# A change to a kernel

A Trainium2 kernel in raw Bass. Each change is traced through the code before it is run; then its result is given, and at the end why.

## The inputs

From the reference program:

~~~python
D_MODEL = 1024
BATCH = 1
SEQ = 1024
DEPTH = 2
N_EVEN = (DEPTH + 1) // 2
N_ODD = DEPTH // 2
POOL_WIDTH = D_MODEL // 2
POOL_WINDOWS = (2, 4, 8, 16)
POOL_GROUPS = len(POOL_WINDOWS)
POOL_GROUP_DIM = POOL_WIDTH // POOL_GROUPS
DIFF_WIDTH = D_MODEL // 2
DIFF_HEAD_DIM = 64
DIFF_HEADS = DIFF_WIDTH // (2 * DIFF_HEAD_DIM)
EVEN_INNER = POOL_WIDTH + DIFF_WIDTH
EVEN_IN_COLS = POOL_WIDTH + 3 * DIFF_WIDTH + EVEN_INNER
EVEN_SPLITS = (POOL_WIDTH, POOL_WIDTH + DIFF_WIDTH, POOL_WIDTH + 2 * DIFF_WIDTH, POOL_WIDTH + 3 * DIFF_WIDTH)
ATTN_BLOCK = 128
RET_HEADS = 8
RET_KEY_DIM = D_MODEL // RET_HEADS
RET_VAL_DIM = D_MODEL // RET_HEADS
RET_QK = RET_HEADS * RET_KEY_DIM
RET_INNER = RET_HEADS * RET_VAL_DIM
RET_IN_COLS = 2 * RET_QK + 2 * RET_INNER
RET_SPLITS = (RET_QK, 2 * RET_QK, 2 * RET_QK + RET_INNER)
RET_CHUNK = 128
EPS = 1e-6
kernel_name = "hybrid_pool_diffattn_retention_gated"
_drawn_inputs = setup_inputs
def setup_inputs(seed: int = 0) -> dict:
    key = jax.random.key(seed)
    ks = jax.random.split(key, 24)
    f32 = jnp.float32
    nrm = lambda k, shape, scale: jax.random.normal(k, shape, f32) * scale
    E, O = N_EVEN, N_ODD
    return {
        "x": jax.random.normal(ks[0], (BATCH, SEQ, D_MODEL), f32),
        "even_ln": 1.0 + nrm(ks[1], (E, D_MODEL), 0.05),
        "even_w_in": nrm(ks[2], (E, D_MODEL, EVEN_IN_COLS), D_MODEL ** -0.5),
        "even_pool_w": nrm(ks[3], (E, POOL_GROUPS, POOL_GROUP_DIM, POOL_GROUP_DIM), POOL_GROUP_DIM ** -0.5),
        "even_pool_scale": 1.0 + nrm(ks[4], (E, POOL_WIDTH), 0.1),
        "even_q_gain": 1.0 + nrm(ks[5], (E, DIFF_HEAD_DIM), 0.05),
        "even_k_gain": 1.0 + nrm(ks[6], (E, DIFF_HEAD_DIM), 0.05),
        "even_lam_q1": nrm(ks[7], (E, DIFF_HEAD_DIM), 0.1),
        "even_lam_k1": nrm(ks[8], (E, DIFF_HEAD_DIM), 0.1),
        "even_lam_q2": nrm(ks[9], (E, DIFF_HEAD_DIM), 0.1),
        "even_lam_k2": nrm(ks[10], (E, DIFF_HEAD_DIM), 0.1),
        "even_head_gain": 1.0 + nrm(ks[11], (E, 2 * DIFF_HEAD_DIM), 0.05),
        "even_w_out": nrm(ks[12], (E, EVEN_INNER, D_MODEL), EVEN_INNER ** -0.5),
        "odd_ln": 1.0 + nrm(ks[13], (O, D_MODEL), 0.05),
        "odd_w_in": nrm(ks[14], (O, D_MODEL, RET_IN_COLS), D_MODEL ** -0.5),
        "odd_norm_g": 1.0 + nrm(ks[15], (O, RET_INNER), 0.05),
        "odd_norm_b": nrm(ks[16], (O, RET_INNER), 0.02),
        "odd_w_out": nrm(ks[17], (O, RET_INNER, D_MODEL), RET_INNER ** -0.5),
    }
def setup_inputs(seed=0):
    import zlib
    import numpy as np
    out = dict(_drawn_inputs(seed))
    spreads = {}
    factors = {'even_q_gain': 3.042,
     'even_k_gain': 2.947,
     'even_lam_k1': 33.104,
     'even_lam_q2': 8.0,
     'even_lam_k2': 31.451,
     'even_head_gain': 2.743,
     'odd_norm_b': 6.076,
     'even_lam_q1': 8.0,
     'odd_norm_g': 2.935}
    for name, (base, spread) in spreads.items():
        noise = np.random.default_rng([zlib.crc32(name.encode()), seed]).standard_normal(out[name].shape)
        drawn = base * np.exp(spread * noise) if base else spread * noise
        out[name] = __import__('jax').numpy.asarray(drawn.astype(out[name].dtype))
    for name, factor in factors.items():
        out[name] = (out[name] * factor).astype(out[name].dtype)
    return out
~~~

## The kernel

This version passes the check below. Parts that the changes do not touch are left out, as marked.

~~~python
import concourse.bass as bass
from concourse import mybir
from contextlib import ExitStack
from functools import partial
import math
D = 1024
SEQ = 1024
P = 128
KT = D // P
NB = SEQ // P
HALF = 512
AH = 4
PG = 4
RH = 8
EPS = 1e-6
LAM_INIT = 0.8 - 0.6 * math.exp(0.0)
NEG = -1e30
OUT0 = 4 * AH + 2 * PG
IN1 = OUT0 + D // P
OUT1 = IN1 + 4 * RH
TILES = OUT1 + D // P
PHASE_TILE = (0, OUT0, IN1, OUT1)
K_ORDER = ([*range(KT)], [4, 5, 6, 7, 3, 2, 1, 0], [*range(KT)], [*range(KT)])
COLS = dict(g0=(0, 8), g1=(8, 8), pool_scale=(16, 4), q_gain=(20, 1), k_gain=(21, 1), head_gain=(22, 1),
            norm_g=(23, 8), norm_b=(31, 8), lam=(39, 256))
N_COLS = 295
CONST = dict(ident=(0, 128), causal=(128, 128), zeta=(256, 8), xi=(264, 8), decay=(272, 8),
             undecay=(280, 8), maps=(288, 2), ones=(290, 1), inv_count=(291, 64))
N_CONST = 355
WARM_UP = 4
Z_LAG = 3
def retention_tile(h, b):
    if h < Z_LAG:
        return 2 * IN1 + 6 * h + b - 2 if b >= 2 else None
    if h < RH:
        return 2 * IN1 + 6 * Z_LAG + 8 * (h - Z_LAG) + b
    return 2 * IN1 + 6 * Z_LAG + 8 * (RH - Z_LAG) + b if b < 2 * Z_LAG else None
def score_parts(b):
    keys = P * (b + 1)
    return [(c, min(HALF, keys - c)) for c in range(0, keys, HALF)]
def turn_parts(b):
    return [(k, min(4, b + 1 - k)) for k in range(0, b + 1, 4)]
def block_before(a, b, lag):
    n = NB * a + b - lag
    return (n // NB, n % NB) if 0 <= n < AH * NB else None
def numbered(keys):
    keys = list(keys)
    assert len(set(keys)) == len(keys)
    return {k: i + 1 for i, k in enumerate(keys)}
SCORES = numbered(("score", a, b, m, i) for a in range(AH) for b in range(NB) for m in range(2)
                  for i in range(len(score_parts(b))))
BLOCKS = numbered((a, b) for a in range(AH) for b in range(NB))
def turn_steps():
    for h in range(AH + 1):
        for b in range(NB):
            if block_before(h - 1, b, 1):
                a1, b1 = block_before(h - 1, b, 1)
                for i in range(len(turn_parts(b1))):
                    yield ("probs", a1, b1, i)
            if h == 0 and b == 3:
                yield ("stat", 0)
            if h == 0 and b == 4:
                yield from [("rms", 0, 0), ("rms", 0, 1)]
            if h >= 1 and b == 1:
                yield from [("v", h - 1, 0), ("v", h - 1, 1)]
            if b == 2 and h >= 2:
                yield from [("headout", h - 2, 0), ("headout", h - 2, 1)]
            if h < AH:
                if b == (4 if h else 5):
                    yield ("qstat", h)
                if b == 5:
                    yield ("kstat", h)
                if b == 6:
                    yield from [("qnorm", h, 0), ("qnorm", h, 1)]
                if b == 7:
                    yield from [("knorm", h, 0), ("knorm", h, 1)]
            if h == AH and b >= 3 and b % 2:
                yield from [("pool", (b - 3) // 2, 0), ("pool", (b - 3) // 2, 1)]
    for i in range(len(turn_parts(NB - 1))):
        yield ("probs", AH - 1, NB - 1, i)
    yield from [("pool", PG - 1, 0), ("pool", PG - 1, 1)]
    yield from [("headout", AH - 1, 0), ("headout", AH - 1, 1)]
    for h in range(RH + 1):
        for b in range(NB):
            if h == 0 and b == 4:
                yield ("stat", 1)
            if h == 0 and b == 5:
                yield from [("rms", 1, 0), ("rms", 1, 1)]
            if h >= 1 and b == 5:
                yield from [("ry", h - 1, 0), ("ry", h - 1, 1)]
            if b == 6 and h < RH:
                yield from [("rk", h, 0), ("rk", h, 1)]
            if b == 7 and h < RH:
                yield from [("rv", h, 0), ("rv", h, 1)]
TURN = numbered(turn_steps())
POWERS = numbered(
# ... lines 97 to 100 left out
WIDE = numbered([("zeros",), ("stat", 0)] + [(c, h) for h in range(AH) for c in "qk"] + [("stat", 1)])
GATES = numbered([("head", a) for a in range(AH)] + [("pool", i, f) for i in range(PG) for f in range(2)]
                 + [("ret", a) for a in range(RH - 1)] + [("ret", RH - 1, 0), ("ret", RH - 1, 1)])
RET_STEPS = ("scores0", "scores1", "add0", "add1", "out0", "out1")
def ret_step(a, name):
    return len(RET_STEPS) * a + RET_STEPS.index(name) + 1
def build_trunk(nc, xT, w_stream, cols_in, const_in, dist_in, pool_w_in, x1T, outT):
    fp32, f32r = mybir.dt.float32, mybir.dt.float32r
    ACT, ALU, AX = mybir.ActivationFunctionType, mybir.AluOpType, mybir.AxisListType
    with ExitStack() as ctx:
        def sb(name, shape, dt=fp32):
            return ctx.enter_context(nc.sbuf_tensor(name, shape, dt))
        def sem(name):
            return ctx.enter_context(nc.semaphore(name))
        x_hi = sb("x_hi", [P, KT, SEQ], f32r)
        x_lo = sb("x_lo", [P, KT, SEQ], f32r)
        state = sb("state", [P, KT, SEQ])
# ... lines 118 to 125 left out
        rms_sq = sb("rms_sq", [P, NB])
        squares = sb("squares", [P, SEQ])
        wide = sb("wide", [P, NB, P])
        qT = sb("qT", [P, 2, SEQ])
        kT = sb("kT", [P, 2, SEQ])
        vT = sb("vT", [P, SEQ])
        v = sb("v", [P, NB, P])
        alibi = sb("alibi", [P, SEQ])
# ... lines 134 to 158 left out
        def col(name, i=0, n=1):
            at, _ = COLS[name]
            return cols[:, at + i:at + i + n]
        def con(name, i=0, n=1):
            at, _ = CONST[name]
            return const[:, at + i:at + i + n]
        ident, causal = con("ident", 0, P), con("causal", 0, P)
        def chunks(ap):
            return ap.rearrange("p (n d) -> p n d", n=NB)
        r_qT, r_kT, r_v = qT[:, 0, :], kT[:, 0, :], v
        k_hat, r_state = chunks(probs[:, 0, 0, :]), chunks(probs[:, 0, 1, :])
        masked, y = chunks(probs[:, 1, 0, :]), chunks(probs[:, 1, 1, :])
        z_now = head_norm[:, :, :].rearrange("p n d -> p (n d)")
        z_last = head_out[:, :, :].rearrange("p n d -> p (n d)")
        residual = probs[:, 1].rearrange("p m (i s) -> p (m i) s", s=HALF)
        square_ring = probs[:, 0].rearrange("p m (i s) -> p (m i) s", s=HALF)
        u_raw, window_sum = (qT[:, 0, :], vT), (kT[:, 0, :], squares)
        pooled = head_norm[:, :, :].rearrange("p n d -> p (n d)")
        pool_gate = (qT[:, 0, :], vT)
        bank = [ctx.enter_context(nc.psum_tensor(f"bank{i}", [P, HALF], fp32)) for i in range(8)]
        ps_proj, ps_turn, ps_score, ps_out = bank[0:2], bank[2:4], bank[4:7], bank[7]
        ps_ret = dict(scores0=bank[4], scores1=bank[5], add0=bank[6], add1=bank[7], out0=bank[4], out1=bank[5])
# ... lines 181 to 202 left out
        s_first = sem("s_first")
# ... lines 204 to 206 left out
        s_exps = sem("s_exps")
        s_link = sem("s_link")
        s_sqh = sem("s_sqh")
        s_score = sem("s_score")
        s_biased = sem("s_biased")
        s_max = sem("s_max")
        s_exp = sem("s_exp")
# ... lines 214 to 217 left out
        s_pool = sem("s_pool")
# ... lines 219 to 223 left out
        def z_buffer(h, b):
            return z_last if b in (2, 3) else z_now
        def placed(t, f):
            return s_placed[f], t + 1
        def turned(key):
            n = TURN[key] - 1
            return s_turned[n % 2], n // 2 + 1
        def ready(phase, k, f):
            if phase == 0:
                return s_x[k][f], 16
            if phase == 1:
                return turned(("headout", k - PG, f)) if k >= PG else (s_mix0, 2 * (PG - 1 - k) + f + 1)
            if phase == 2:
                return placed(OUT0 + k, f)
            return s_mix, 2 * k + f + 1
        def half(f):
            return slice(f * HALF, (f + 1) * HALF)
        def tok(n):
            return slice(n * P, (n + 1) * P)
        block = ctx.enter_context(nc.Block())
        @block.sync
        def _(sp):
# ... lines 246 to 248 left out
            def load_weights(t):
                if t >= 2:
                    sp.wait_ge(s_wlo, t - 1)
                sp.dma_start(w_raw[:, t % 2], w_stream[t]).then_inc(s_raw[t % 2], 16)
# ... lines 253 to 258 left out
            for t in range(2, TILES + 4):
                if t < TILES:
                    load_weights(t)
                for layer, first, source in ((0, OUT0, xT_v), (1, OUT1, x1_v)):
# ... lines 263 to 274 left out
                    if 0 <= e < KT:
                        for f in range(2):
                            sp.wait_ge(*placed(first + e, f))
                            if layer:
                                sp.dma_start(out_v[:, e, half(f)], state[:, e, half(f)]).then_inc(s_out, 16)
                            else:
                                sp.dma_start(x1_v[:, e, half(f)], state[:, e, half(f)]).then_inc(s_x1, 16)
            sp.wait_ge(s_out, 16 * 2 * KT)
        @block.gpsimd
        def _(pool):
            nc.gpsimd.memset(minus_half[:], -0.5).then_inc(s_half, 1)
            pool.wait_ge(s_half, 1)
            def argument(key):
                if key[0] in ("head", "group"):
                    return s_powin, key[1] + 1 + (AH if key[0] == "group" else 0)
                return turned(key if key[0] == "stat" else (key[0] + "stat", key[1]))
            levels = [0]
            def windows(i):
                pool.wait_ge(*placed(OUT0 - 2 * PG + i, 1))
                if i:
                    pool.wait_ge(s_pool, i)
                for j in range(PG - i):
                    total, into, shift = window_sum[(j - 1) % 2] if j else u_raw[i % 2], window_sum[j % 2], 1 << j
                    nc.gpsimd.tensor_copy(into[:, 0:shift], total[:, 0:shift])
                    nc.gpsimd.tensor_tensor(into[:, shift:], total[:, shift:], total[:, 0:SEQ - shift],
                                            ALU.add).then_inc(s_level, 1)
                    levels[0] += 1
                    pool.wait_ge(s_level, levels[0])
            for key, i in POWERS.items():
                n = 16 if key[0] in ("q", "k") else NB
                pool.wait_ge(*argument(key))
                nc.gpsimd.tensor_tensor(pow_out[:, i % 2, 0:n], pow_in[:, 0:n], minus_half[:, 0:n],
                                        ALU.pow).then_inc(s_pow, 1)
# ... lines 308 to 311 left out
        def _(pe):
            def project(n, *steps):
                t, f = n // 2, n % 2
                if f == 0:
# ... lines 316 to 332 left out
            def turn_bank(key):
                n = TURN[key] - 1
                if n >= 2:
                    pe.wait_ge(s_turned[n % 2], n // 2)
                return ps_turn[n % 2]
            def turn4(key, source, *after):
                if after:
                    pe.wait_ge(*after)
                into = turn_bank(key)
                for i in range(4):
                    last = nc.tensor.transpose(into[:, tok(i)], source(i), ident)
                last.then_inc(s_turn, 1)
            def both_halves(name, *rest, source, after):
                return [partial(turn4, (name, *rest, f), lambda i, f=f: source(4 * f + i), *after) for f in range(2)]
            def turn_wide(name, *rest, column):
                return both_halves(name, *rest, source=lambda i: wide[:, i, :], after=(s_wide, WIDE[column]))
            def token_stats(layer):
                pe.wait_ge(s_acc, 2 * KT * (layer + 1))
                into = turn_bank(("stat", layer))
                for n in range(NB):
                    last = nc.tensor.matmul(into[:, n:n + 1], squares[:, tok(n)], con("ones"), start=True, stop=True)
                last.then_inc(s_turn, 1)
            def head_stats(name, h, squared):
                pe.wait_ge(s_sqh, squared)
                into = turn_bank((name, h))
                for n in range(NB):
                    last = nc.tensor.matmul(into[:, 2 * n:2 * n + 2], squares[:, tok(n)], con("maps", 0, 2),
                                            start=True, stop=True)
                last.then_inc(s_turn, 1)
            def scores(a, b):
                if b == 0:
                    pe.wait_ge(*turned(("knorm", a, 1)))
                for m in range(2):
                    rows = slice(64 * m, 64 * m + 64)
                    for i, (c, n) in enumerate(score_parts(b)):
                        step = SCORES["score", a, b, m, i]
                        if step > 3:
                            pe.wait_ge(s_biased, step - 3)
                        nc.tensor.matmul(ps_score[(step - 1) % 3][:, 0:n], qT[rows, a % 2, tok(b)],
                                         kT[rows, a % 2, c:c + n], start=True, stop=True).then_inc(s_score, 1)
            def turn_probs_part(a, b, i, k0, n):
                pe.wait_ge(s_comb, BLOCKS[a, b])
                into = turn_bank(("probs", a, b, i))
                for j in range(n):
                    last = nc.tensor.transpose(into[:, tok(j)], probs[:, b % 2, 0, tok(k0 + j)], ident)
                last.then_inc(s_turn, 1)
            def turn_probs(a, b):
                return [partial(turn_probs_part, a, b, i, k0, n) for i, (k0, n) in enumerate(turn_parts(b))]
            def values(a, b):
                if b == 0:
                    pe.wait_ge(*turned(("v", a, 0)))
                    pe.wait_ge(*turned(("v", a, 1)))
                pe.wait_ge(*turned(("probs", a, b, len(turn_parts(b)) - 1)))
                if BLOCKS[a, b] > 1:
                    pe.wait_ge(s_kept, BLOCKS[a, b] - 1)
                for k in range(b + 1):
                    last = nc.tensor.matmul(ps_out[:, 0:P], probsT[:, k, :], v[:, k, :],
                                            start=(k == 0), stop=(k == b))
                last.then_inc(s_av, 1)
            def turn_head_output(a):
                return both_halves("headout", a, source=lambda i: head_norm[:, i, :], after=(s_hnorm, a + 1))
            def pool_product(i, f):
                pe.wait_ge(s_pool, i + 1)
                nc.tensor.matmul(turn_bank(("pool", i, f))[:], pool_w[:, PG - 1 - i, :],
                                 pooled[:, half(f)], start=True, stop=True).then_inc(s_turn, 1)
            pe.wait_ge(s_wide, 1)
            for _ in range(WARM_UP):
                nc.tensor.matmul(ps_score[0][:], wide[:, 0, :], wide[:, 0:4, :], start=True, stop=True)
            for h in range(AH + 1):
                for b in range(NB):
                    if h == 0 and b == 2:
                        pe.wait_ge(s_small, 48)
                    if h >= 1 and b:
                        scores(h - 1, b)
                    if block_before(h - 1, b, 2):
                        values(*block_before(h - 1, b, 2))
                    steps = []
                    if h >= 1 and not b:
                        steps += [partial(scores, h - 1, b)]
                    if block_before(h - 1, b, 1):
                        steps += turn_probs(*block_before(h - 1, b, 1))
                    if h == 0 and b == 3:
                        steps += [partial(token_stats, 0)]
                    if h == 0 and b == 4:
                        steps += turn_wide("rms", 0, column=("stat", 0))
                    if h >= 1 and b == 1:
                        steps += both_halves("v", h - 1, source=lambda i: vT[:, tok(i)],
                                             after=placed(4 * h - 2, 1) if h >= 2 else (s_first, 3))
                    if h >= 2 and b == 2:
                        steps += turn_head_output(h - 2)
                    if h < AH and b == (4 if h else 5):
# ... lines 424 to 446 left out
            def outputs(a):
                for g in range(2):
                    pe.wait_ge(s_mask, 2 * a + g + 1)
                    pe.wait_ge(s_state, 2 * a + g + 1)
                    for n in range(4 * g, 4 * g + 4):
                        into = ps_ret[f"out{g}"][:, tok(n % 4)]
                        last = nc.tensor.matmul(into, masked[:, n, :], r_v[:, n, :], start=True, stop=(n == 0))
                        if n:
                            last = nc.tensor.matmul(into, r_qT[:, tok(n)], r_state[:, n - 1, :],
                                                    start=False, stop=True)
                    last.then_inc(s_ret, 1)
# ... lines 458 to 503 left out
        def _(act):
# ... lines 505 to 507 left out
            def weights_hi(t):
                if t < TILES:
                    act.wait_ge(s_raw[t % 2], 16 * (t // 2 + 1))
                    if t >= 2:
                        act.wait_ge(s_proj, 2 * (t - 1))
                    nc.scalar.copy(w_hi[:, t % 2], w_raw[:, t % 2]).then_inc(s_whi, 1)
            def split_hi(phase, f, tiles=range(KT)):
                if phase:
                    act.wait_ge(s_proj, 2 * PHASE_TILE[phase] - 1 + f)
                for i in tiles:
                    k = K_ORDER[phase][i]
                    act.wait_ge(*ready(phase, k, f))
                    if phase in (0, 2):
                        nc.scalar.activation(x_hi[:, k, half(f)], state[:, k, half(f)], ACT.Identity,
                                             scale=col("g0" if phase == 0 else "g1", k)).then_inc(s_xhi, 1)
                    else:
                        nc.scalar.copy(x_hi[:, k, half(f)], state[:, k, half(f)]).then_inc(s_xhi, 1)
            def token_square(n, layer, k, f):
                act.wait_ge(*ready(2 * layer, k, f))
                if n >= 4:
                    act.wait_ge(s_acc, n - 3)
                if n == 2 * KT:
                    act.wait_ge(s_turn, TURN["probs", AH - 1, NB - 2, 1])
                nc.scalar.activation(square_ring[:, n % 4, :], state[:, k, half(f)], ACT.Square).then_inc(s_sq, 1)
            def from_turn(key, n):
                act.wait_ge(s_turn, TURN[key])
                return ps_turn[(TURN[key] - 1) % 2][:, 0:n]
            def copy_turned(key, out):
                nc.scalar.copy(out, from_turn(key, out.free_size())).then_inc(turned(key)[0], 1)
            def scale_pooled(i):
                g = PG - 1 - i
                for f in range(2):
                    key = ("pool", i, f)
                    nc.scalar.activation(state[:, g, half(f)], from_turn(key, HALF), ACT.Identity,
                                         scale=col("pool_scale", g)).then_inc(turned(key)[0], 1)
            def copy_probs(a, b):
                if BLOCKS[a, b] > 1:
                    act.wait_ge(s_av, BLOCKS[a, b] - 1)
                for i, (k0, n) in enumerate(turn_parts(b)):
                    copy_turned(("probs", a, b, i), probsT[:, k0:k0 + n, :])
            def keep_values(a, b):
                act.wait_ge(s_av, BLOCKS[a, b])
                if b == 0:
                    if a >= 1:
                        act.wait_ge(s_hnorm, a)
                act.wait_ge(s_kept, BLOCKS[a, b] - 1) if BLOCKS[a, b] > 1 else None
                nc.scalar.activation(junk_act[:], ps_out[:, 0:P], ACT.Square, accum_out=head_sq[:, a % 2, b:b + 1])
                nc.scalar.copy(head_out[:, b, :], ps_out[:, 0:P]).then_inc(s_kept, 1)
            act.wait_ge(s_half, 1)
            nc.scalar.activation(junk_act[:, 0:16], minus_half[:], ACT.Identity)
# ... lines 558 to 561 left out
            for h in range(AH + 1):
                a = h - 1
                for b in range(NB):
                    if h >= 1 and b == 0:
                        act.wait_ge(*placed(4 * a + 3, 1))
                        nc.scalar.activation(state[:, PG + a, :], state[:, PG + a, :], ACT.Silu).then_inc(s_gate, 1)
                    if h >= 1:
                        act.wait_ge(s_max, BLOCKS[a, b])
                        for m in range(2):
                            here = probs[:, b % 2, m, 0:P * (b + 1)]
                            last = nc.scalar.activation(
                                here, here, ACT.Exp, bias=neg_max[:, b % 2, m:m + 1],
                                accum_out=row_sum1[:, b % 2:b % 2 + 1] if m else row_sum0[:, a % 2, b:b + 1])
                        last.then_inc(s_exp, 1)
                        if block_before(a, b, 2):
                            keep_values(*block_before(a, b, 2))
                    if b % 2 == 0:
                        weights_hi(4 * h + b // 2 + 1)
                    if h == 0 and b in (0, 2):
                        for n in range(4) if b == 0 else range(4, 2 * KT):
# ... lines 582 to 588 left out
                    if h < AH and b in ((3, 4) if h else (4, 5)):
                        i = b - 3 if h else b - 4
                        act.wait_ge(*placed(4 * h + i, 1) if h else (s_first, i + 1))
                        act.wait_ge(s_turn, TURN[("qstat", h) if i else ("kstat", h - 1) if h else ("stat", 0)])
                        nc.scalar.activation(squares[:], (kT if i else qT)[:, h % 2, :],
                                             ACT.Square).then_inc(s_sqh, 1)
                    if block_before(a, b, 1):
                        copy_probs(*block_before(a, b, 1))
                    if h == AH and b >= 3 and b % 2:
                        scale_pooled((b - 3) // 2)
                    if h >= 1 and b == 1:
                        if h >= 2:
                            act.wait_ge(s_av, BLOCKS[h - 2, NB - 1])
                        for f in range(2):
                            copy_turned(("v", a, f), v[:, 4 * f:4 * f + 4, :])
            for j in range(2 * PG):
                if j % 2 == 0:
                    weights_hi(OUT0 - PG + j // 2 + 1)
                if j < 2:
# ... lines 608 to 612 left out
                if j == 2 * PG - 1:
                    split_hi(1, 0)
                act.wait_ge(*placed(OUT0 - PG + j // 2, j % 2))
                gate = pool_gate[j // 2 % 2][:, half(j % 2)]
                nc.scalar.activation(gate, gate, ACT.Silu).then_inc(s_gate, 1)
# ... lines 618 to 677 left out
        def _(dve):
            links = [0]
            def link(ins):
                links[0] += 1
                ins.then_inc(s_link, 1)
                dve.wait_ge(s_link, links[0])
            def weights_lo(t):
                if t < TILES:
                    dve.wait_ge(s_whi, t + 1)
                    nc.vector.tensor_tensor(w_lo[:, t % 2], w_raw[:, t % 2], w_hi[:, t % 2].bitcast(fp32),
                                            ALU.subtract).then_inc(s_wlo, 1)
            def split_lo(phase, f, tiles=range(KT)):
                for i in tiles:
                    k = K_ORDER[phase][i]
                    dve.wait_ge(s_xhi, 2 * KT * phase + KT * f + i + 1)
                    x, hi, lo = state[:, k, half(f)], x_hi[:, k, half(f)].bitcast(fp32), x_lo[:, k, half(f)]
                    if phase in (0, 2):
                        nc.vector.scalar_tensor_tensor(lo, x, col("g0" if phase == 0 else "g1", k), hi,
                                                       ALU.mult, ALU.subtract).then_inc(s_xlo, 1)
                    else:
                        nc.vector.tensor_tensor(lo, x, hi, ALU.subtract).then_inc(s_xlo, 1)
            def add_square(n, k, f):
                dve.wait_ge(s_sq, n + 1)
                total, sq = squares[:, half(f)], square_ring[:, n % 4, :]
                if k == 0:
                    nc.vector.tensor_copy(total, sq).then_inc(s_acc, 1)
                else:
                    dve.wait_ge(s_acc, n)
                    nc.vector.tensor_tensor(total, total, sq, ALU.add).then_inc(s_acc, 1)
            def from_turn(key, n=HALF):
                dve.wait_ge(s_turn, TURN[key])
                return ps_turn[(TURN[key] - 1) % 2][:, 0:n]
            def pow_of(key, n):
                dve.wait_ge(s_pow, POWERS[key])
                return pow_out[:, POWERS[key] % 2, 0:n]
            def pow_slot(key, n):
                if POWERS[key] > 1:
                    dve.wait_ge(s_pow, POWERS[key] - 1)
                return pow_in[:, 0:n]
            def times_rms(n, out):
                dve.wait_ge(s_proj, n + 1)
                nc.vector.tensor_tensor(out, ps_proj[n % 2][:], rms[:, half(n % 2)], ALU.mult).then_inc(s_placed[n % 2], 1)
            def token_stats(layer):
                key = ("stat", layer)
                nc.vector.tensor_scalar(pow_slot(key, NB), from_turn(key, NB), 1.0 / D, EPS, ALU.mult,
                                        ALU.add).then_inc(turned(key)[0], 1)
                r = pow_of(key, NB)
                nc.vector.tensor_copy(rms_col[:], r)
                nc.vector.tensor_tensor(rms_sq[:], r, r, ALU.mult)
                if layer:
                    dve.wait_ge(s_turn, TURN["knorm", AH - 1, 1])
                nc.vector.tensor_copy(wide[:], r.unsqueeze(2).to_broadcast([P, NB, P])).then_inc(s_wide, 1)
            def head_stats(name, key):
                nc.vector.tensor_scalar(pow_slot(key, 16), from_turn(name, 16), 1.0 / 64, EPS, ALU.mult,
                                        ALU.add).then_inc(turned(name)[0], 1)
            def head_wide(key, used):
                dve.wait_ge(s_turn, TURN[used])
                nc.vector.tensor_copy(wide[:].rearrange("p n (m c) -> p (n m) c", m=2),
                                      pow_of(key, 16).unsqueeze(2).to_broadcast([P, 16, 64])).then_inc(s_wide, 1)
            def normalise(name, h, x, gain):
                for f in range(2):
                    key = (name, h, f)
                    here = x[:, h % 2, half(f)]
                    nc.vector.scalar_tensor_tensor(here, here, gain, from_turn(key), ALU.mult,
                                                   ALU.mult).then_inc(turned(key)[0], 1)
            def biased_scores(a, b):
                if b == 0:
                    if a:
                        dve.wait_ge(s_biased, SCORES["score", a - 1, NB - 1, 1, 1])
                    link(nc.vector.tensor_scalar(alibi[:], alibi[:], 0.25, None, ALU.mult))
                parts = score_parts(b)
                now = BLOCKS[a, b]
                if now > 2:
                    ab, bb = (a, b - 2) if b >= 2 else (a - 1, b + NB - 2)
                    dve.wait_ge(s_turn, TURN["probs", ab, bb, len(turn_parts(bb)) - 1])
                    dve.wait_ge(s_comb, now - 2)
                for m in range(2):
                    for i, (c, n) in enumerate(parts):
                        step = SCORES["score", a, b, m, i]
                        dve.wait_ge(s_score, step)
                        at = SEQ - P - P * b + c
                        nc.vector.tensor_tensor_reduce(
                            out=probs[:, b % 2, m, c:c + n], in0=ps_score[(step - 1) % 3][:, 0:n],
                            in1=alibi[:, at:at + n], scale=1.0, scalar=-3.0e38, op0=ALU.add, op1=ALU.max,
                            accum_out=row_max[:, b % 2, m, i:i + 1]).then_inc(s_biased, 1)
                dve.wait_ge(s_biased, step)
                nc.vector.tensor_reduce(neg_max[:, b % 2, :], row_max[:, b % 2, :, 0:len(parts)], axis=AX.X,
                                        op=ALU.max, negate=True).then_inc(s_max, 1)
            def combine(a, b):
                dve.wait_ge(s_exp, BLOCKS[a, b])
                s = b % 2
                link(nc.vector.reciprocal(ratio[:, s, 0:1], row_sum1[:, s:s + 1]))
                link(nc.vector.scalar_tensor_tensor(ratio[:, s, 1:2], row_sum0[:, a % 2, b:b + 1], ratio[:, s, 0:1],
                                                    neg_lam[:], ALU.mult, ALU.mult))
                keys = P * (b + 1)
                nc.vector.scalar_tensor_tensor(probs[:, s, 0, 0:keys], probs[:, s, 1, 0:keys], ratio[:, s, 1:2],
                                               probs[:, s, 0, 0:keys], ALU.mult, ALU.add).then_inc(s_comb, 1)
            def head_power(a):
                dve.wait_ge(s_kept, BLOCKS[a, NB - 1])
                total = row_sum0[:, a % 2, :]
                link(nc.vector.scalar_tensor_tensor(tiny[:, 0:NB], total, EPS, total, ALU.mult, ALU.mult))
                nc.vector.scalar_tensor_tensor(pow_slot(("head", a), NB), head_sq[:, a % 2, :], 1.0 / P, tiny[:, 0:NB],
                                               ALU.mult, ALU.add).then_inc(s_powin, 1)
            def head_normalise(a):
                f = pow_of(("head", a), NB)
                if a:
                    dve.wait_ge(s_turn, TURN[("pool", PG - 1, 1) if a == AH - 1 else ("headout", a - 1, 1)])
                nc.vector.tensor_tensor(head_norm[:], head_out[:], f.unsqueeze(2).to_broadcast([P, NB, P]),
                                        ALU.mult).then_inc(s_hnorm, 1)
            def head_gate(a):
                dve.wait_ge(s_gate, GATES["head", a])
                for f in range(2):
                    key, gate = ("headout", a, f), state[:, PG + a, half(f)]
                    nc.vector.scalar_tensor_tensor(gate, from_turn(key), head_gain[:], gate, ALU.mult,
                                                   ALU.mult).then_inc(turned(key)[0], 1)
            def pool_group(i):
                g = PG - 1 - i
                dve.wait_ge(s_level, sum(range(PG - i, PG + 1)))
                u, total, out, few = u_raw[i % 2], window_sum[g % 2], pooled, 16
                dve.wait_ge(s_turn, TURN[("pool", i - 1, 1) if i else ("headout", AH - 2, 1)])
                nc.vector.scalar_tensor_tensor(out[:, few:], total[:, few:], 1.0 / (2 << g), u[:, few:],
                                               ALU.mult, ALU.subtract)
                link(nc.vector.tensor_tensor(tiny[:], total[:, 0:few], con("inv_count", few * g, few), ALU.mult))
                nc.vector.tensor_tensor(out[:, 0:few], tiny[:], u[:, 0:few], ALU.subtract).then_inc(s_pool, 1)
                dve.wait_ge(s_pool, i + 1)
            def gate_pooled(i, f):
                dve.wait_ge(s_gate, GATES["pool", i, f])
                dve.wait_ge(*turned(("pool", i, f)))
                x = state[:, PG - 1 - i, half(f)]
                nc.vector.tensor_tensor(x, x, pool_gate[i % 2][:, half(f)], ALU.mult).then_inc(s_mix0, 1)
                dve.wait_ge(s_mix0, 2 * i + f + 1)
            def gate_output(i, b):
                dve.wait_ge(s_gate, GATES["ret", i])
                dve.wait_ge(*turned(("ry", i, 1)))
                for f in range(2):
                    x = state[:, i, half(f)]
                    nc.vector.tensor_tensor(x, x, z_buffer(RH, b)[:, half(f)], ALU.mult).then_inc(s_mix, 1)
            def gate_last(f):
                dve.wait_ge(s_gate, GATES["ret", RH - 1, f])
                dve.wait_ge(*turned(("ry", RH - 1, f)))
                x = state[:, RH - 1, half(f)]
                nc.vector.tensor_tensor(x, x, z_now[:, half(f)], ALU.mult).then_inc(s_mix, 1)
            def add_residual(n, layer):
                t, f = n // 2, n % 2
                d = t - (OUT1 if layer else OUT0)
                slot = 2 * (d % 2) + f
                dve.wait_ge(s_proj, n + 1)
                dve.wait_ge(s_res[slot], 16 * (4 * layer + d // 2 + 1))
                nc.vector.tensor_tensor(state[:, d, half(f)], ps_proj[f][:], residual[:, slot, :],
                                        ALU.add).then_inc(s_placed[f], 1)
# ... lines 828 to 832 left out
            for h in range(AH + 1):
                a = h - 1
                for b in range(NB):
                    if h >= 1:
                        biased_scores(a, b)
                    if b == 2 and a >= 1:
                        head_normalise(a - 1)
# ... lines 840 to 843 left out
                    if h == AH:
                        into = u_raw[b // 2 % 2]
                    else:
                        into = (qT[:, h % 2, :], kT[:, h % 2, :], vT, state[:, PG + h, :])[b // 2]
                    if h == 0 and b < 6:
                        dve.wait_ge(s_proj, b + 1)
                        nc.vector.tensor_copy(into[:, half(b % 2)], ps_proj[b % 2][:]).then_inc(s_placed[b % 2], 1)
                        for n in (range(3), range(3, 8), range(8, 2 * KT))[b] if b < 3 else ():
                            add_square(n, n % KT, n // KT)
# ... lines 853 to 859 left out
                    if h == 0 and b == 4:
                        dve.wait_ge(*turned(("rms", 0, 1)))
                    if h == 0 and b in (4, 5):
                        for i, x in ((0, qT[:, 0, :]), (1, kT[:, 0, :])) if b == 4 else ((2, vT[:]),):
                            dve.wait_ge(*placed(i, 1))
                            nc.vector.tensor_tensor(x, x, rms[:], ALU.mult).then_inc(s_first, 1)
                    if h == 0 and b == 4:
                        for m in range(2):
# ... lines 868 to 884 left out
                    if h < AH:
# ... lines 886 to 891 left out
                            normalise("qnorm", h, qT, q_gain[:])
                            head_wide(("k", h), ("qnorm", h, 1))
                        if b == 7:
                            normalise("knorm", h, kT, col("k_gain"))
            for j in range(2 * PG):
                if j == 2:
                    head_normalise(AH - 1)
                if j % 2 == 0:
# ... lines 900 to 1010 left out
    def put(name, value):
        at, n = CONST[name]
        const[:, at:at + n] = value
# ... lines 1014 to 1026 left out
def kernel(x, even_ln, even_w_in, even_pool_w, even_pool_scale, even_q_gain, even_k_gain,
# ... lines 1028 to 1032 left out
    def column_tiles(w, starts):
        w4 = np.asarray(w[0]).reshape(KT, P, -1)
        return [np.ascontiguousarray(w4[:, :, c:c + P].transpose(1, 0, 2)) for c in starts]
# ... lines 1036 to 1048 left out
    def by_partition(a):
        return np.asarray(a[0]).reshape(-1, P).T
# ... lines 1051 to 1061 left out
    args = [nc.dram_tensor(f"in_{name}", a.shape, fp32, kind="ExternalInput").ap() for name, a in arrays.items()]
    x1T = nc.dram_tensor("x1T_dram", (D, SEQ), fp32, kind="Internal").ap()
    outT = nc.dram_tensor("outT_dram", (D, SEQ), fp32, kind="ExternalOutput").ap()
# ... lines 1065 to 1068 left out
~~~

## The check

Each version is built for the chip and then run in the instruction-level simulator with its race detector on. The run must end, and the outputs must be finite and agree with the reference within bounds. A version can fail by a data race, a semaphore race, a deadlock, NaN or inf, wrong values, a read of memory that it has not written, or a refusal by the build. The simulator fills memory that was never written with NaN and refuses most reads of bytes that still belong to an earlier tile.

## Change 1, to the kernel above

~~~diff
--- before.py
+++ after.py
@@ -27,6 +27,7 @@
 CONST = dict(ident=(0, 128), causal=(128, 128), zeta=(256, 8), xi=(264, 8), decay=(272, 8),
              undecay=(280, 8), maps=(288, 2), ones=(290, 1), inv_count=(291, 64))
 N_CONST = 355
+MIN_COLUMNS = 256
 WARM_UP = 4
 Z_LAG = 3
 def retention_tile(h, b):
@@ -49,10 +50,13 @@
     return {k: i + 1 for i, k in enumerate(keys)}
 SCORES = numbered(("score", a, b, m, i) for a in range(AH) for b in range(NB) for m in range(2)
                   for i in range(len(score_parts(b))))
+SPLITS = numbered((a, x, f) for a in range(AH) for f in range(2) for x in "qk")
 BLOCKS = numbered((a, b) for a in range(AH) for b in range(NB))
 def turn_steps():
     for h in range(AH + 1):
         for b in range(NB):
+            if h >= 1 and b == 1:
+                yield from [("v", h - 1, 0), ("v", h - 1, 1)]
             if block_before(h - 1, b, 1):
                 a1, b1 = block_before(h - 1, b, 1)
                 for i in range(len(turn_parts(b1))):
@@ -61,8 +65,6 @@
                 yield ("stat", 0)
             if h == 0 and b == 4:
                 yield from [("rms", 0, 0), ("rms", 0, 1)]
-            if h >= 1 and b == 1:
-                yield from [("v", h - 1, 0), ("v", h - 1, 1)]
             if b == 2 and h >= 2:
                 yield from [("headout", h - 2, 0), ("headout", h - 2, 1)]
             if h < AH:
@@ -126,8 +128,11 @@
         rms_sq = sb("rms_sq", [P, NB])
         squares = sb("squares", [P, SEQ])
         wide = sb("wide", [P, NB, P])
-        qT = sb("qT", [P, 2, SEQ])
-        kT = sb("kT", [P, 2, SEQ])
+        qT = sb("qT", [P, SEQ])
+        kT = sb("kT", [P, SEQ])
+        q_split = sb("q_split", [P, 2, SEQ], f32r)
+        k_twice = sb("k_twice", [P, 2, SEQ], f32r)
+        k_low = sb("k_low", [P, SEQ], f32r)
         vT = sb("vT", [P, SEQ])
         v = sb("v", [P, NB, P])
         alibi = sb("alibi", [P, SEQ])
@@ -165,16 +170,16 @@
         ident, causal = con("ident", 0, P), con("causal", 0, P)
         def chunks(ap):
             return ap.rearrange("p (n d) -> p n d", n=NB)
-        r_qT, r_kT, r_v = qT[:, 0, :], kT[:, 0, :], v
+        r_qT, r_kT, r_v = qT, kT, v
         k_hat, r_state = chunks(probs[:, 0, 0, :]), chunks(probs[:, 0, 1, :])
         masked, y = chunks(probs[:, 1, 0, :]), chunks(probs[:, 1, 1, :])
         z_now = head_norm[:, :, :].rearrange("p n d -> p (n d)")
         z_last = head_out[:, :, :].rearrange("p n d -> p (n d)")
         residual = probs[:, 1].rearrange("p m (i s) -> p (m i) s", s=HALF)
         square_ring = probs[:, 0].rearrange("p m (i s) -> p (m i) s", s=HALF)
-        u_raw, window_sum = (qT[:, 0, :], vT), (kT[:, 0, :], squares)
+        u_raw, window_sum = (qT, vT), (kT, squares)
         pooled = head_norm[:, :, :].rearrange("p n d -> p (n d)")
-        pool_gate = (qT[:, 0, :], vT)
+        pool_gate = (qT, vT)
         bank = [ctx.enter_context(nc.psum_tensor(f"bank{i}", [P, HALF], fp32)) for i in range(8)]
         ps_proj, ps_turn, ps_score, ps_out = bank[0:2], bank[2:4], bank[4:7], bank[7]
         ps_ret = dict(scores0=bank[4], scores1=bank[5], add0=bank[6], add1=bank[7], out0=bank[4], out1=bank[5])
@@ -207,6 +212,8 @@
         s_exps = sem("s_exps")
         s_link = sem("s_link")
         s_sqh = sem("s_sqh")
+        s_shi = sem("s_shi")
+        s_slo = sem("s_slo")
         s_score = sem("s_score")
         s_biased = sem("s_biased")
         s_max = sem("s_max")
@@ -291,8 +298,7 @@
             levels = [0]
             def windows(i):
                 pool.wait_ge(*placed(OUT0 - 2 * PG + i, 1))
-                if i:
-                    pool.wait_ge(s_pool, i)
+                pool.wait_ge(*(s_pool, i) if i else (s_slo, SPLITS[AH - 1, "k", 1]))
                 for j in range(PG - i):
                     total, into, shift = window_sum[(j - 1) % 2] if j else u_raw[i % 2], window_sum[j % 2], 1 << j
                     nc.gpsimd.tensor_copy(into[:, 0:shift], total[:, 0:shift])
@@ -361,15 +367,20 @@
                 last.then_inc(s_turn, 1)
             def scores(a, b):
                 if b == 0:
-                    pe.wait_ge(*turned(("knorm", a, 1)))
+                    pe.wait_ge(s_slo, SPLITS[a, "k", 0])
+                if b == NB // 2:
+                    pe.wait_ge(s_slo, SPLITS[a, "k", 1])
                 for m in range(2):
                     rows = slice(64 * m, 64 * m + 64)
                     for i, (c, n) in enumerate(score_parts(b)):
                         step = SCORES["score", a, b, m, i]
                         if step > 3:
                             pe.wait_ge(s_biased, step - 3)
-                        nc.tensor.matmul(ps_score[(step - 1) % 3][:, 0:n], qT[rows, a % 2, tok(b)],
-                                         kT[rows, a % 2, c:c + n], start=True, stop=True).then_inc(s_score, 1)
+                        n = max(n, MIN_COLUMNS)
+                        into = ps_score[(step - 1) % 3][:, 0:n]
+                        nc.tensor.matmul(into, q_split[:, m, tok(b)], k_twice[:, m, c:c + n], start=True, stop=False)
+                        nc.tensor.matmul(into, q_split[rows, m, tok(b)], k_low[rows, c:c + n],
+                                         start=False, stop=True).then_inc(s_score, 1)
             def turn_probs_part(a, b, i, k0, n):
                 pe.wait_ge(s_comb, BLOCKS[a, b])
                 into = turn_bank(("probs", a, b, i))
@@ -407,17 +418,17 @@
                     if block_before(h - 1, b, 2):
                         values(*block_before(h - 1, b, 2))
                     steps = []
-                    if h >= 1 and not b:
-                        steps += [partial(scores, h - 1, b)]
+                    if h >= 1 and b == 1:
+                        steps += both_halves("v", h - 1, source=lambda i: vT[:, tok(i)],
+                                             after=placed(4 * h - 2, 1) if h >= 2 else (s_first, 3))
                     if block_before(h - 1, b, 1):
                         steps += turn_probs(*block_before(h - 1, b, 1))
+                    if h >= 1 and b == 0:
+                        steps += [partial(scores, h - 1, 0)]
                     if h == 0 and b == 3:
                         steps += [partial(token_stats, 0)]
                     if h == 0 and b == 4:
                         steps += turn_wide("rms", 0, column=("stat", 0))
-                    if h >= 1 and b == 1:
-                        steps += both_halves("v", h - 1, source=lambda i: vT[:, tok(i)],
-                                             after=placed(4 * h - 2, 1) if h >= 2 else (s_first, 3))
                     if h >= 2 and b == 2:
                         steps += turn_head_output(h - 2)
                     if h < AH and b == (4 if h else 5):
@@ -534,6 +545,19 @@
                 return ps_turn[(TURN[key] - 1) % 2][:, 0:n]
             def copy_turned(key, out):
                 nc.scalar.copy(out, from_turn(key, out.free_size())).then_inc(turned(key)[0], 1)
+            def split_qk_hi(a, x, f):
+                if a:
+                    act.wait_ge(s_score, SCORES["score", a - 1, NB - 1, 1, 1])
+                act.wait_ge(*turned((x + "norm", a, f)))
+                for m in range(2):
+                    rows = slice(64 * m, 64 * m + 64)
+                    others = slice(64 - 64 * m, 128 - 64 * m)
+                    if x == "q":
+                        last = nc.scalar.copy(q_split[rows, m, half(f)], qT[rows, half(f)])
+                    else:
+                        nc.scalar.copy(k_twice[rows, m, half(f)], kT[rows, half(f)])
+                        last = nc.scalar.copy(k_twice[others, m, half(f)], kT[rows, half(f)])
+                last.then_inc(s_shi, 1)
             def scale_pooled(i):
                 g = PG - 1 - i
                 for f in range(2):
@@ -565,6 +589,9 @@
                     if h >= 1 and b == 0:
                         act.wait_ge(*placed(4 * a + 3, 1))
                         nc.scalar.activation(state[:, PG + a, :], state[:, PG + a, :], ACT.Silu).then_inc(s_gate, 1)
+                    if h >= 1 and b == 0:
+                        split_qk_hi(a, "q", 1)
+                        split_qk_hi(a, "k", 1)
                     if h >= 1:
                         act.wait_ge(s_max, BLOCKS[a, b])
                         for m in range(2):
@@ -575,6 +602,8 @@
                         last.then_inc(s_exp, 1)
                         if block_before(a, b, 2):
                             keep_values(*block_before(a, b, 2))
+                    if h < AH and b == 7:
+                        split_qk_hi(h, "q", 0)
                     if b % 2 == 0:
                         weights_hi(4 * h + b // 2 + 1)
                     if h == 0 and b in (0, 2):
@@ -590,17 +619,19 @@
                         i = b - 3 if h else b - 4
                         act.wait_ge(*placed(4 * h + i, 1) if h else (s_first, i + 1))
                         act.wait_ge(s_turn, TURN[("qstat", h) if i else ("kstat", h - 1) if h else ("stat", 0)])
-                        nc.scalar.activation(squares[:], (kT if i else qT)[:, h % 2, :],
+                        nc.scalar.activation(squares[:], (kT if i else qT)[:],
                                              ACT.Square).then_inc(s_sqh, 1)
-                    if block_before(a, b, 1):
-                        copy_probs(*block_before(a, b, 1))
-                    if h == AH and b >= 3 and b % 2:
-                        scale_pooled((b - 3) // 2)
                     if h >= 1 and b == 1:
                         if h >= 2:
                             act.wait_ge(s_av, BLOCKS[h - 2, NB - 1])
                         for f in range(2):
                             copy_turned(("v", a, f), v[:, 4 * f:4 * f + 4, :])
+                    if block_before(a, b, 1):
+                        copy_probs(*block_before(a, b, 1))
+                    if h == AH and b >= 3 and b % 2:
+                        scale_pooled((b - 3) // 2)
+                    if h < AH and b == 7:
+                        split_qk_hi(h, "k", 0)
             for j in range(2 * PG):
                 if j % 2 == 0:
                     weights_hi(OUT0 - PG + j // 2 + 1)
@@ -737,9 +768,21 @@
             def normalise(name, h, x, gain):
                 for f in range(2):
                     key = (name, h, f)
-                    here = x[:, h % 2, half(f)]
+                    here = x[:, half(f)]
                     nc.vector.scalar_tensor_tensor(here, here, gain, from_turn(key), ALU.mult,
                                                    ALU.mult).then_inc(turned(key)[0], 1)
+            def split_qk_lo(a, x, f):
+                dve.wait_ge(s_shi, SPLITS[a, x, f])
+                for m in range(2):
+                    rows = slice(64 * m, 64 * m + 64)
+                    others = slice(64 - 64 * m, 128 - 64 * m)
+                    if x == "q":
+                        last = nc.vector.tensor_tensor(q_split[others, m, half(f)], qT[rows, half(f)],
+                                                       q_split[rows, m, half(f)].bitcast(fp32), ALU.subtract)
+                    else:
+                        last = nc.vector.tensor_tensor(k_low[rows, half(f)], kT[rows, half(f)],
+                                                       k_twice[rows, m, half(f)].bitcast(fp32), ALU.subtract)
+                last.then_inc(s_slo, 1)
             def biased_scores(a, b):
                 if b == 0:
                     if a:
@@ -833,6 +876,11 @@
             for h in range(AH + 1):
                 a = h - 1
                 for b in range(NB):
+                    if h < AH and b == 7:
+                        split_qk_lo(h, "q", 0)
+                    if h >= 1 and b == 0:
+                        split_qk_lo(a, "q", 1)
+                        split_qk_lo(a, "k", 1)
                     if h >= 1:
                         biased_scores(a, b)
                     if b == 2 and a >= 1:
@@ -844,7 +892,9 @@
                     if h == AH:
                         into = u_raw[b // 2 % 2]
                     else:
-                        into = (qT[:, h % 2, :], kT[:, h % 2, :], vT, state[:, PG + h, :])[b // 2]
+                        into = (qT, kT, vT, state[:, PG + h, :])[b // 2]
+                    if 1 <= h < AH and b < 4 or h == AH and b < 2:
+                        dve.wait_ge(s_slo, SPLITS[a, "qk"[b // 2], b % 2])
                     if h == 0 and b < 6:
                         dve.wait_ge(s_proj, b + 1)
                         nc.vector.tensor_copy(into[:, half(b % 2)], ps_proj[b % 2][:]).then_inc(s_placed[b % 2], 1)
@@ -860,7 +910,7 @@
                     if h == 0 and b == 4:
                         dve.wait_ge(*turned(("rms", 0, 1)))
                     if h == 0 and b in (4, 5):
-                        for i, x in ((0, qT[:, 0, :]), (1, kT[:, 0, :])) if b == 4 else ((2, vT[:]),):
+                        for i, x in ((0, qT[:]), (1, kT[:])) if b == 4 else ((2, vT[:]),):
                             dve.wait_ge(*placed(i, 1))
                             nc.vector.tensor_tensor(x, x, rms[:], ALU.mult).then_inc(s_first, 1)
                     if h == 0 and b == 4:
@@ -893,6 +943,7 @@
                             head_wide(("k", h), ("qnorm", h, 1))
                         if b == 7:
                             normalise("knorm", h, kT, col("k_gain"))
+                            split_qk_lo(h, "k", 0)
             for j in range(2 * PG):
                 if j == 2:
                     head_normalise(AH - 1)
~~~

### Trace

Step 1. The diff, in order.
- `MIN_COLUMNS = 256`; `SPLITS` numbers (a, x, f).
- `turn_steps`: the `v` turns move ahead of the `probs` turns at b == 1.
- `qT`, `kT` shrink to [P, SEQ]; `q_split`, `k_twice` [P, 2, SEQ] and `k_low` [P, SEQ] are added in f32r. The aliases `r_qT`, `u_raw`, `window_sum`, `pool_gate` follow.
- Semaphores `s_shi`, `s_slo` are added; `windows(0)` waits on `s_slo`.
- PE `scores`: new waits, two matmuls per part into banks 4 to 6; `scores(h-1, 0)` moves behind `turn_probs`, and the `v` turns move ahead of it.
- ACT: `split_qk_hi` with four call sites; `copy_turned` of `v` moves ahead of `copy_probs`.
- DVE: `split_qk_lo` with call sites at the top of b == 7, at b == 0 of the next head, and after `knorm`; new waits before `qT`/`kT` are overwritten.

Step 2. Numbering. `for a ... for f ... for x in "qk"` gives (0,q,0)=1, (0,k,0)=2, (0,q,1)=3, (0,k,1)=4, (1,q,0)=5, up to (3,k,1)=16. DVE issues q0 at b=7, k0 after `knorm`, then q1 and k1 at the next b=0. ACT calls q0, k0, q1, k1 at the matching places. Both increment in the numbered order, so the counts mean what the waits expect.

Step 3. Do the matmuls give q·k? For m=0, `q_split[0:64]` holds the rounded q and `q_split[64:128]` the remainder, from `qT[rows] - q_split[rows]`. `k_twice` holds rounded k in both halves. The 128-row product is q_hi·k_hi + q_lo·k_hi, and the 64-row product over `k_low[rows]` adds q_hi·k_lo. The first has `start=True, stop=False`, the second `start=False, stop=True`, into the same columns. The dropped term is lo·lo. The arithmetic is sound.

Step 4. Does the widening to 256 columns read unwritten bytes? At b=0 the part (0,128) becomes 0:256, inside half 0, covered by `SPLITS[a,"k",0]`. At b=4 the part (512,128) becomes 512:768, inside half 1, and `if b == NB // 2` waits for (k,1). At b=6 (512,384) stays. The bank holds 512 columns, and `biased_scores` reads only its own n. Nothing is read too early.

Step 5. Operand rules. `tensor_tensor(q_split[others...], qT[rows], q_split[rows]...)` has both SBUF inputs starting on the same quadrant, 0 or 64; the Trainium skill's Vector engine page warns about inputs that start in different quadrants, which does not arise here. The output on another quadrant is not an input. SBUF grows by 20 - 8 = 12 KiB per partition; part of the allocations is left out, so no total is formed.

Step 6. Head 0. At h=0, b=7 DVE begins with `split_qk_lo(0,"q",0)`, waiting `s_shi >= 1`. ACT at h=0 skips the `if h >= 1` block and reaches `split_qk_hi(0,"q",0)`, which waits only for `turned(("qnorm",0,0))`, given by DVE's `normalise` at b=6. DVE passes. For k0, `normalise("knorm", ...)` precedes `split_qk_lo(h,"k",0)`, and ACT needs that turn's increment. Both advance.

Step 7. At h=1, b=0 ACT waits `placed(3, 1)` for its gate, then runs splits q1 and k1 (`s_shi` = 3, 4) ahead of `act.wait_ge(s_max, 1)`. DVE runs `split_qk_lo` q1 and k1 ahead of `biased_scores(0,0)`. No cycle is visible. DVE's overwrites of `qT` then wait `s_slo >= 1` and 3, already past or on their way.

Step 8. Does the same order hold at h=1, b=7? DVE's iteration opens with
`if h < AH and b == 7: split_qk_lo(h, "q", 0)`,
whose first line is `dve.wait_ge(s_shi, SPLITS[a, x, f])`, here `s_shi >= 5`. Only after that comes `if h >= 1: biased_scores(a, b)`, here `biased_scores(0, 7)`, which ends in the eighth `s_max` increment.

ACT's iteration at h=1, b=7 first meets `act.wait_ge(s_max, BLOCKS[a, b])`, with `BLOCKS[0,7] = 8`. The exps and `keep_values` follow, and only then `if h < AH and b == 7: split_qk_hi(h, "q", 0)`, the fifth `s_shi` increment.

So DVE holds until `s_shi` reaches 5, which ACT gives after `s_max` reaches 8, which DVE gives after its wait. Before these points `s_shi` is 4 and `s_max` is 7.

Step 9. Could another writer break the circle? `s_shi` is incremented in the printed lines by `split_qk_hi` only, and `s_max` by `biased_scores` only. The call sites of both splits are added lines shown whole. The one remaining `split_qk_hi` call in that ACT iteration, (1,k,0), comes later still.

Step 10. A second tie points the same way. `split_qk_hi(1,"q",0)` with a=1 also waits `s_score >= SCORES["score",0,7,1,1]`. Block (0,7) has two parts for each m, four steps, over three banks; its last step waits `s_biased >= step - 3`, the first `biased_scores` step of that same block. DVE has not reached it. Even if ACT skipped the `s_max` wait, that score would never be issued.

Step 11. The remaining places. `v` before `probs` is consistent in `turn_steps`, PE and ACT: at h=1, b=1 the numbers, the transposes and the copies all go v, then probs. `scores(h-1,0)` behind `turn_probs` of block (h-2,7) depends on where `combine` is called, and that line is left out; it concerns h=2, after the stall. `windows(0)` waits `s_slo >= 16`, later still.

Step 12. The stall of step 8 depends on program order in two in-order instruction streams, so it is met on every schedule at the second head's last block. The score arithmetic, the column widening and the split numbering closed. A space refusal cannot be formed from the printed lines and is the chief alternative. The forecast is a deadlock between DVE and ACT at h=1, b=7.

Verdict before the run: it deadlocks (chance of passing: 3 in 100).

### Result

The version deadlocked.

~~~text
DeadlockException: Deadlock detected!
simulate(): machine quiescent with 22 timeline(s) still parked — deadlock:
  core 0 I-1079: parked on SemWait { wait: SyncWait { sync_type: semaphore, id: 153, ant_name: Some("s_biased"), wait_mode: sem_ge_imm, wait_value: Some(21), wait_reg: None }, receive_overhead_ns: 29 }
  core 0 I-355: parked on SemWait { wait: SyncWait { sync_type: semaphore, id: 140, ant_name: Some("s_powin"), wait_mode: sem_ge_imm, wait_value: Some(1), wait_reg: None }, receive_overhead_ns: 35 }
[cut]
~~~

## Trying a fix

Step 8 found this fault. The parked wait `s_biased` >= 21 is the PE's before score step 24 of block (0,7), as step 10 predicted; DVE, held on `s_shi` >= 5, has not supplied step 21. The parked `s_powin` >= 1 is the Pool engine waiting for a later head power.

~~~diff
--- before.py
+++ after.py
@@ -877,6 +877,4 @@
                 a = h - 1
                 for b in range(NB):
-                    if h < AH and b == 7:
-                        split_qk_lo(h, "q", 0)
                     if h >= 1 and b == 0:
                         split_qk_lo(a, "q", 1)
@@ -884,4 +882,6 @@
                     if h >= 1:
                         biased_scores(a, b)
+                    if h < AH and b == 7:
+                        split_qk_lo(h, "q", 0)
                     if b == 2 and a >= 1:
                         head_normalise(a - 1)
~~~

`biased_scores` now gives `s_max` 8 before DVE waits for `s_shi` 5, so ACT can reach the q split, and the last score of the old head is issued. Split numbers keep their order and no count changes. The main risk is hidden: at h=2, b=0 `scores(1, 0)` stands behind `turn_probs` of (0,7), which stalls if the left-out call of `combine` follows `biased_scores(1, 0)`. Chance of passing: 77 in 100.

The patched version passed the check.

The pass confirms that the moved q split ends the circle and that the `combine` risk named in the forecast did not arise; the patched version was not run on a chip. It cures the fault and keeps the whole change. The splits at b=0 already match ACT's order and need no mending.

## Why change 1 failed

The rule comes from the code, together with the strict FIFO that the Trainium skill's PSUM page, "PSUM — Partial Sum Buffer", gives for ScalarE and VectorE: a wait must not precede, on its own engine, the instruction its increment depends on. Before the change DVE normalised `qT` itself and PE read it from there, so no ACT split stood between them and DVE had no `s_shi` wait. Every order of events hits the circle, so a chip would hang too (not run).

The trace in hindsight. Step 8 decided it, and step 10 found the second tie.

Step 12 is false at "the second head's last block": the stalled block is (0,7), the first head's last, while the split being waited for belongs to the second head.

Step 6 places `normalise` of `qnorm` "at b=6", but the condition around that call is left out, so this rests on the turn order. Step 11 says openly that `combine`'s call site is left out.

The patched version keeps every other part of the change. In the simulator its pass settles the `scores(h-1,0)` doubt of step 11. The trace named no separate second fault; step 10's tie goes with the same repair.

To carry over. When a change adds a two-engine handoff inside a pipelined loop, check at a trip where the other handoffs are live that each engine's new wait stands after the instruction the other engine needs first. The first trip, h=0, passes here because ACT's `s_max` wait and the split's `s_score` wait are both skipped.
